# A change to a kernel

A Trainium2 kernel in Tile. Each change is traced through the code before it is run; then its result is given, and at the end why.

## The inputs

From the reference program:

~~~python
D_MODEL = 1024
BATCH = 1
SEQ = 512
DEPTH = 2
HEAD_DIM = 64
ROPE_DIM = HEAD_DIM // 4
ROPE_THETA = 500000.0
Q_BLOCK = 128
NEG_INF = -1e30
RMS_EPS = 1e-6
NSA_HEADS = 4
NSA_CMP_LEN = 32
NSA_CMP_STRIDE = 16
NSA_CMP_HIDDEN = 128
NSA_SEL_LEN = 64
NSA_SEL_TOPK = 16
NSA_WINDOW = 512
NSA_FORCE_SCORE = 1e4
DIL_PATTERNS = ((128, 1), (512, 4), (2048, 16))
DIL_HEADS_PER_GROUP = 2
DIL_HEADS = DIL_HEADS_PER_GROUP * len(DIL_PATTERNS)
FOX_HEADS = 6
D_FF = 2816
NSA_Q_W = NSA_HEADS * HEAD_DIM
NSA_KV_W = 6 * HEAD_DIM
NSA_GATE_W = 3 * NSA_HEADS
DIL_W = DIL_HEADS * HEAD_DIM
DIL_OUT_W = DIL_HEADS_PER_GROUP * HEAD_DIM
FOX_W = FOX_HEADS * HEAD_DIM
IN_WIDTHS = (NSA_Q_W, NSA_KV_W, NSA_GATE_W, 3 * DIL_W, 3 * FOX_W, FOX_HEADS, 3 * D_MODEL)
IN_COLS = sum(IN_WIDTHS)
kernel_name = 'hybrid_nsa_dilated_fox_macaron_block'
_drawn_inputs = setup_inputs
def setup_inputs(seed: int = 0) -> dict:
    key = jax.random.key(seed)
    ks = jax.random.split(key, 17)
    L, D = DEPTH, D_MODEL
    def nrm(k, shape, scale):
        return jax.random.normal(k, shape, jnp.float32) * scale
    return {
        'x': nrm(ks[0], (BATCH, SEQ, D), 1.0),
        'c': nrm(ks[1], (BATCH, D), 1.0),
        'ada_w': nrm(ks[2], (L, D, 9 * D), 0.5 * D ** -0.5),
        'ada_b': nrm(ks[3], (L, 9 * D), 0.02),
        'norm_g': 1.0 + nrm(ks[4], (L, 3, D), 0.05),
        'final_norm_g': 1.0 + nrm(ks[5], (D,), 0.05),
        'ffn_w_in': nrm(ks[6], (L, 2, D, 2 * D_FF), D ** -0.5),
        'ffn_w_out': nrm(ks[7], (L, 2, D_FF, D), D_FF ** -0.5),
        'mix_w_in': nrm(ks[8], (L, D, IN_COLS), D ** -0.5),
        'nsa_cmp_pe': nrm(ks[9], (L, 2, NSA_CMP_LEN, HEAD_DIM), 0.1),
        'nsa_cmp_w1': nrm(ks[10], (L, 2, NSA_CMP_LEN * HEAD_DIM, NSA_CMP_HIDDEN), (NSA_CMP_LEN * HEAD_DIM) ** -0.5),
        'nsa_cmp_w2': nrm(ks[11], (L, 2, NSA_CMP_HIDDEN, HEAD_DIM), NSA_CMP_HIDDEN ** -0.5),
        'fox_f_bias': jax.random.uniform(ks[12], (L, FOX_HEADS), jnp.float32, 1.0, 6.0),
        'br_w_nsa': nrm(ks[13], (L, NSA_Q_W, D), NSA_Q_W ** -0.5),
        'br_w_dil': nrm(ks[14], (L, DIL_OUT_W, D), DIL_OUT_W ** -0.5),
        'br_w_fox': nrm(ks[15], (L, FOX_W, D), FOX_W ** -0.5),
        'mix_w_out': nrm(ks[16], (L, D, D), D ** -0.5),
    }
def setup_inputs(seed=0):
    import zlib
    import numpy as np
    out = dict(_drawn_inputs(seed))
    spreads = {}
    factors = {'ada_b': 2.703, 'norm_g': 3.174, 'nsa_cmp_pe': 8.0}
    for name, (base, spread) in spreads.items():
        noise = np.random.default_rng([zlib.crc32(name.encode()), seed]).standard_normal(out[name].shape)
        drawn = base * np.exp(spread * noise) if base else spread * noise
        out[name] = jnp.asarray(drawn.astype(out[name].dtype))
    for name, factor in factors.items():
        out[name] = (out[name] * factor).astype(out[name].dtype)
    return out
~~~

## The kernel

This version passes the check below. Parts that the changes do not touch are left out, as marked.

~~~python
from contextlib import ExitStack
import numpy as np
import concourse.bass as bass
import concourse.tile as tile
from concourse import mybir
# ... lines 6 to 12 stand in the diff
P = 128
D = 1024
S = 512
L = 2
FF = 2816
NK = D // P
NT = S // P
NF = FF // P
HF = NF // 2
NEG = -1e30
EPS = 1e-6
SCALE = 0.125
# ... lines 25 to 28 left out
def _constants():
# ... lines 30 to 44 left out
    oneh = np.zeros((P, 6))
    oneh[np.arange(6), np.arange(6)] = oneh[32 + np.arange(6), np.arange(6)] = 1.0
# ... lines 47 to 49 left out
    at, off = {}, 0
    for k, v in cols.items():
        at[k] = (off, off + v.shape[1])
# ... lines 53 to 56 left out
SW = 4 * 274
def f32(ap):
    return ap.bitcast(F32)
# ... lines 60 to 80 left out
    br_b,
    br_c,
    mix_out,
    out,
):
    nc = tc.nc
    V, A, G, T = nc.vector, nc.scalar, nc.gpsimd, nc.tensor
# ... lines 88 to 93 stand in the diff
    ps_s = ctx.enter_context(tc.tile_pool(name="ps_s", bufs=2, space=bass.MemoryType.PSUM))
    ps_t = ctx.enter_context(tc.tile_pool(name="ps_t", bufs=2, space=bass.MemoryType.PSUM))
    ps_o = ctx.enter_context(tc.tile_pool(name="ps_o", bufs=2, space=bass.MemoryType.PSUM))
    def g(dt=F32, name="g", tag="g"):
        return gen.tile([P, 512], dt, tag=tag, name=name, bufs=BUFS[tag])
    def st(cols=4, name="st"):
        return small.tile([P, cols], F32, tag=f"st{cols}", name=name, bufs=12)
    def bank(pool, tag):
        return pool.tile([P, 512], F32, tag=tag, name=tag)
    def mm():
        return bank(ps_mm, "mm")
    def ss():
        return bank(ps_s, "s")
    def tt():
        return bank(ps_t, "t")
    now = [0.0]
    def mul(o, w, x, start, stop):
        T.matmul(o, w, x, start=start, stop=stop)
        now[0] += max(256, o.free_size()) / 2400
    def tpose(o, x):
        T.transpose(o, x, ident)
        now[0] += 0.11
    def sub(o, a, b):
        V.tensor_tensor(o, a, b, ALU.subtract)
    def split(hi, lo, src):
        A.copy(hi, src)
        sub(lo, src, f32(hi))
    cst = keep.tile([P, _NCONST], F32, name="cst")
    nc.sync.dma_start(cst, consts)
    def C(name):
# ... lines 124 to 130 stand in the diff
    nc.sync.dma_start(cond, c_row.to_broadcast([P, D]))
    A.activation(cond, cond, AF.Silu)
    ng = keep.tile([P, L * 3 * NK], F32, name="ng")
# ... lines 134 to 141 stand in the diff
        hi = slabs.tile([P, SW], F32R, tag="hi", name="hi", bufs=4)
        lo = slabs.tile([P, SW], F32R, tag="lo", name="lo", bufs=4)
        split(hi[:, :cols], lo[:, :cols], raw[:, :cols])
        return hi, lo
    def wk(slab_, k):
        return slab_[0][:, k * P : k * P + P], slab_[1][:, k * P : k * P + P]
    mods = []
    for l in range(L):
        m = keep.tile([P, 72], F32, name=f"mod{l}")
        b = keep.tile([P, 72], F32, name=f"adab{l}")
        nc.sync.dma_start(b, ada_b[l])
        for j in (1, 4, 7):
            V.tensor_scalar(b[:, j * 8 : j * 8 + 8], b[:, j * 8 : j * 8 + 8], 1.0, None, ALU.add)
        mods.append((m, b))
    def ada(l, j, k):
        m, b = mods[l]
        raw = slabs.tile([P, SW], F32, tag="raw", name="raw", bufs=3)
        nc.sync.dma_start(raw[:, :D], ada_w[l, j, k])
        col = slice(j * 8 + k, j * 8 + k + 1)
        V.scalar_tensor_tensor(raw[:, :D], raw[:, :D], 1.0, cond, ALU.mult, ALU.mult, accum_out=m[:, col])
        if j % 3 == 0:
            V.tensor_tensor(m[:, col], m[:, col], b[:, col], ALU.add)
        elif j % 3 == 1:
            gi = (l * 3 + j // 3) * NK + k
            V.scalar_tensor_tensor(m[:, col], m[:, col], b[:, col], ng[:, gi : gi + 1], ALU.add, ALU.mult)
        else:
            V.tensor_scalar(m[:, col], m[:, col], b[:, col], 0.5, ALU.add, ALU.mult)
    def do(jobs, n=1):
        for _ in range(min(n, len(jobs))):
            ada(*jobs.pop(0))
    def mod(l, j, k):
        return mods[l][0][:, j * 8 + k : j * 8 + k + 1]
    HALVES = (slice(0, 256), slice(256, 512))
    ALL = (slice(0, 512),)
    def square(acc, k, cs):
        if k == 0:
            A.activation(acc[:, cs], h[k][:, cs], AF.Square)
        else:
# ... lines 180 to 187 stand in the diff
        ms = st(4, "ms")
# ... lines 189 to 210 stand in the diff
            mul(ps, wh, xh, i == 0, False)
            mul(ps, wh, xl, False, False)
            mul(ps, wl, xh, False, i == n - 1)
            yield 0
# ... lines 215 to 249 stand in the diff
            def load(f):
                i = f - half * HF
                tag = "st" if i < 7 else "y"
                hid.append((g(F32R, "hh", tag), g(F32R, "hl", tag)))
                do(jobs)
                return slab(w_in[l, s, f, 0]), slab(w_in[l, s, f, 1])
            def act(f, cs, pg, pu):
                hi, lo = hid[f - half * HF]
                v = g(name="v")[:, : cs.stop - cs.start]
                A.activation(v, pg, AF.Silu)
                V.tensor_tensor(v, v, pu, ALU.mult)
# ... lines 261 to 275 stand in the diff
                ps = mm(), mm()
                for o, x in zip(ps, sl):
                    fm(o, parts([wk(x, k) for k in range(NK)], n))
                act(f, ALL[0], *ps)
            def weights(d):
# ... lines 281 to 289 stand in the diff
            wh, wl = (x[:, (k % 4) * ncols : (k % 4 + 1) * ncols] for x in sl[k // 4])
            mul(ps[:, :ncols], xh[:, tok], wh, k == 0, False)
            mul(ps[:, :ncols], xh[:, tok], wl, False, False)
            mul(ps[:, :ncols], xl[:, tok], wh, False, k == NK - 1)
            yield 0
    def tm_slabs(l, ci, ncols):
        return [slab(w_tm[l, ci, i][:, : 4 * ncols], 4 * ncols) for i in range(2)]
    def tm_chunk(nx, l, ci, ncols, evac):
        sl = tm_slabs(l, ci, ncols)
        for t in range(NT):
            ps = mm()
            yield from tm_steps(ps, sl, nx, t, ncols)
            evac(t, ps)
    def tm_tile():
        return gen.tile([P, NT, 4, 64], F32, tag="tm", name="tm", bufs=2)
    def rope(tm, nh):
# ... lines 306 to 321 left out
        ps = bank(ps_t, "t")
# ... lines 323 to 329 left out
    def q_stacks(ps, perm=False):
# ... lines 331 to 340 left out
    def k_pair(ps, perm=False):
        ds = []
        for e in range(2):
            src = vp(ps[64 * e : 64 * e + 64], perm)
            d, k2 = g(F32R, "kd", "st"), g(F32R, "k2", "st")
            for o in range(2):
                rows = slice(64 * o, 64 * o + 64)
# ... lines 348 to 351 left out
    def scores(o, q, qs, k, ks):
        mul(o, q[:, qs], k[0][:, ks], True, False)
        mul(o, q[:, qs], k[1][:, ks], False, True)
    def maxadd(o, s, m, acc, first=None):
        V.tensor_tensor_reduce(o, s, m, 1.0, -3.0e38 if first is None else first, ALU.add, ALU.max, acc)
    def negate(mx):
        nb = st(4, "nb")
        V.tensor_scalar(nb[:, : mx.shape[-1]], mx, -SCALE, None, ALU.mult)
        return nb
    def pv(o, v, ph, pl, start, stop):
        mul(o, v, ph, start, False)
        mul(o, v, pl, False, stop)
    def halves(y, ps, e, vo=lambda x: x, vi=lambda x: x):
        tmp = g(name="tmp")
        n = ps.shape[-1]
        A.copy(tmp[0:64, :n], ps[64:128])
        V.tensor_tensor(vo(y[64 * e : 64 * e + 64]), vi(ps[0:64]), vi(tmp[0:64, :n]), ALU.add)
    def vtile():
        return gen.tile([P, NT, 2, 2, 64], F32R, tag="v", name="v", bufs=4)
    def v_evac(v, t, src):
        split(v[:, t, :, 0, :], v[:, t, :, 1, :], src.rearrange("p (h d) -> p h d", d=64))
    def vs(v, t, hh):
        return v[:, t, hh, :, :]
# ... lines 375 to 383 stand in the diff
                if wait is None:
                    active.remove(step)
                else:
                    step[1] = now[0] + wait
                continue
            if filler is None:
                i = next((i for i, f in enumerate(fillers) if f[0]() <= now[0]), None)
                filler = None if i is None else fillers.pop(i)[1]
            if filler is not None:
# ... lines 393 to 403 stand in the diff
        def after(*names):
            return lambda: max([ready.get(x, 1e9) for x in names], default=0.0)
        def copier(tm):
            def evac(t, ps):
                A.copy(tm[:, t], ps[:, :256].rearrange("p (h d) -> p h d", d=64))
            return evac
        def proj(src, out):
            sl = slab(src)
            ps = mm()
            yield from fm_steps(ps, parts([wk(sl, k) for k in range(NK)], nx))
            out(ps)
        def v_transposed(src, perm):
            pt = tt()
            for t in range(NT):
                tpose(pt[:, t * P : t * P + P], src[:, t * P : t * P + P])
            v = vtile()
# ... lines 420 to 443 stand in the diff
        gf = small.tile([P, NT, 18], F32, tag="gf", name="gf", bufs=2)
        def evac_b(t, ps):
            v_evac(vn, t, ps[:, :128])
            v_evac(vd0, t, ps[:, 128:256])
            A.copy(gf[:, t, :], ps[:, 256:274])
        for _ in tm_chunk(nx, l, 2, 274, evac_b):
            pass
        gate = small.tile([P, NT, 12], F32, tag="gate", name="gate", bufs=2)
        A.activation(gate, gf[:, :, 0:12], AF.Tanh, scale=0.5)
        V.tensor_scalar(gate, gate, 0.5, 0.5, ALU.mult, ALU.add)
        w2 = small.tile([P, 3, 64], F32, tag="w2", name="w2", bufs=1)
        nc.sync.dma_start(w2, cmp_w2[l])
        w2h = small.tile([P, 3, 64], F32R, tag="w2h", name="w2h", bufs=1)
        w2l = small.tile([P, 3, 64], F32R, tag="w2l", name="w2l", bufs=1)
        split(w2h, w2l, w2)
        pe = small.tile([P, 2, 16], F32, tag="pe", name="pe", bufs=2)
# ... lines 460 to 481 left out
        def compress():
# ... lines 483 to 485 left out
            for j in range(2):
                ph = ss()
                for half in range(2):
                    sl = slab(cmp_w1[l, j, half])
# ... lines 490 to 495 left out
                hid = small.tile([P, 32], F32, tag="hid", name="hid", bufs=2)
# ... lines 497 to 526 left out
        qst, kn = [], {}
        def nsa_stacks():
            kn[1] = k_dup(transposed(tmk, 0, dup=True))
            yield 2
            kn[2] = k_dup(transposed(tmk, 1, dup=True))
            qst.extend(q_stacks(transposed(tmq, 0)))
            yield 2
            qst.extend(q_stacks(transposed(tmq, 2)))
            mark("nsa", 2)
# ... lines 536 to 541 left out
        def ot_done(i):
# ... lines 543 to 546 left out
            qs = slice(i * P, (i + 1) * P)
# ... lines 548 to 558 left out
        def nsa_cmp(i):
            qs = slice(i * P, (i + 1) * P)
            ps = ss()
            for hd in range(4):
                scores(ps[:, hd * 32 : hd * 32 + 32], qst[hd], qs, kc, slice(0, 32))
            pc = small.tile([P, 4, 32], F32, tag="pc", name="pc", bufs=2)
            V.tensor_tensor(
                pc,
                ps[:, :128].rearrange("p (h n) -> p h n", n=32),
                C("cmp")[:, i * 32 : i * 32 + 32].unsqueeze(1).to_broadcast([P, 4, 32]),
                ALU.add,
            )
            mx, den = st(4, "mx"), st(4, "den")
            V.tensor_reduce(mx, pc, AX.X, ALU.max)
            V.tensor_tensor(pc, pc, mx.unsqueeze(2).to_broadcast([P, 4, 32]), ALU.subtract)
            A.activation(pc, pc, AF.Exp, scale=SCALE)
            V.tensor_reduce(den, pc, AX.X, ALU.add)
            V.reciprocal(den, den)
            V.tensor_tensor(den, den, gate[:, i, 0:12:3], ALU.mult)
            if i == 0:
                V.tensor_scalar(den, den, C("valid"), None, ALU.mult)
            V.tensor_tensor(pc, pc, den.unsqueeze(2).to_broadcast([P, 4, 32]), ALU.mult)
            yield 5
            pt = tt()
            tpose(pt[:, :P], pc)
            pth, ptl = g(F32R, "pth"), g(F32R, "ptl")
            split(pth[:, :P], ptl[:, :P], pt[:, :P])
            yield 2
            ot, n, first = ot_of(i)
            for hd in range(4):
                cols = slice(hd * P, hd * P + P)
                pv(ot[:, cols], vcm[0][:, hd], pth[:, :P], ptl[:, :P], first, n == 1 and hd == 3)
            ots[i][2] = False
            ot_done(i)
        def nsa_unit(i, br):
            qs = slice(i * P, (i + 1) * P)
            N = (i + 1) * P
            mx = st(4, "mx")
# ... lines 597 to 611 stand in the diff
            normalise(units, den)
            yield 4 + 0.7 * (i + 1)
# ... lines 614 to 620 stand in the diff
            yield from pv_steps(range(i + 1), turn, lambda j, x: nsa_pv(i, br, j, x))
        def nsa_pv(i, br, j, x):
            ot, n, first = ot_of(i)
            pv(ot, vs(vn, j, br - 1), *x, first, n == 1)
# ... lines 625 to 638 stand in the diff
        def dil_proj(gi):
            tmd[gi] = tm_tile()
            yield from tm_chunk(nx, l, 3 + gi, 256, copier(tmd[gi]))
            rope(tmd[gi], 4)
            do(jobs)
            if gi:
                src = g(name="vsrc")
                yield from proj(w_fm[l, gi - 1], lambda ps: A.copy(vw(src, True), vp(ps, True)))
                vd[gi] = v_transposed(src, True)
            mark(f"dp{gi}", 2)
        def dil_stacks(gi):
            q = q_stacks(transposed(tmd[gi], 0), perm=gi > 0)
            dst[gi] = q, k_pair(transposed(tmd[gi], 2), perm=gi > 0)
            og[gi] = [g(name="og"), 2]
            mark(f"ds{gi}", 4)
            yield 0
        def dil_end(gi):
            og[gi][1] -= 1
            if og[gi][1] == 0:
                mark(f"dil{gi}", 2)
        def dil0(e):
            qd, kd = dst[0][0][e], dst[0][1][e]
            mx = st(4, "mx")
# ... lines 662 to 675 stand in the diff
            V.reciprocal(den, den)
            normalise(units, den)
# ... lines 678 to 692 stand in the diff
                       b == 0, b == n - 1)
            yield from pv_steps(range(NT), turn, use)
            halves(og[0][0], ot, e)
            dil_end(0)
        def dil_unit(gi, e):
            if gi == 0:
                yield from dil0(e)
                return
            qd, kd = dst[gi][0][e], dst[gi][1][e]
            ps = ss()
            for r in range(4):
# ... lines 704 to 717 stand in the diff
            normalise(units, den)
            yield 6
            pt = tt()
            for r in range(4):
                tpose(pt[:, r * P : r * P + P], p3[:, r])
            th, tl = g(F32R, "pth"), g(F32R, "ptl")
            split(th, tl, pt)
            yield 1.5
            ot = bank(ps_o, "o")
            for r in range(4):
                rs = slice(r * P, r * P + P)
                pv(ot[:, rs], vs(vd[gi], r, e), th[:, rs], tl[:, rs], True, True)
            halves(og[gi][0], ot, e, vo=lambda x: x.rearrange("p (a r) -> p r a", r=4),
                   vi=lambda x: x.rearrange("p (r a) -> p r a", r=4))
            dil_end(gi)
        yb = []
        def dil_merge():
# ... lines 735 to 744 left out
            for gi in range(3):
                pt = tt()
# ... lines 747 to 771 left out
        cums, vfx, fst, fy = [], {}, {}, {}
        yc = {}
        def fox_v(ci):
# ... lines 775 to 780 left out
            else:
                src = g(name="vsrc")
                yield from proj(w_fm[l, 2], lambda ps: A.copy(src, ps))
                vfx[2] = v_transposed(src, False)
            mark(f"fv{ci}", 2)
        def fox_cum():
            fb = small.tile([6, 1], F32, tag="fb", name="fb", bufs=2)
            nc.sync.dma_start(fb, fox_b[l])
            pf = tt()
            for t in range(NT):
                tpose(pf[0:6, t * P : t * P + P], gf[:, t, 12:18])
            z, e_, cum = g(name="z"), g(name="e"), g(name="cum")
            z, e_, cum = z[0:6], e_[0:6], cum[0:6]
            A.activation(z, pf[0:6], AF.Identity, bias=fb)
            A.activation(e_, z, AF.Abs)
            A.activation(e_, e_, AF.Exp, scale=-1.0)
            A.activation(e_, e_, AF.Ln, bias=1.0)
# ... lines 798 to 804 stand in the diff
            mark("cum", 8)
            yield 0
        def fox_proj(pair):
            box = []
            yield from proj(w_fm[l, 3 + 2 * pair], lambda ps: box.append(q_stacks(ps)))
            yield from proj(w_fm[l, 4 + 2 * pair], lambda ps: box.append(k_pair(ps)))
            fst[pair] = box
            fy[pair] = [g(name="y"), 2]
# ... lines 813 to 844 stand in the diff
            yield 7
            ot = bank(ps_o, "o")
# ... lines 847 to 853 stand in the diff
                return th, tl
            def use(j, x):
                cs = slice(j * P, S)
                pv(ot[:, cs], vs(vfx[pair], j, e), x[0][:, cs], x[1][:, cs], j == 0, j == NT - 1)
            yield from pv_steps(range(NT), turn, use)
            y = fy[pair]
# ... lines 860 to 865 left out
        acc, brs = {}, {}
        def gate_a(d):
            x = g(name="acc", tag="y")
            yield from proj(w_mg[l, 0, d], lambda ps: A.activation(x, ps, AF.Tanh, scale=0.5))
# ... lines 870 to 872 left out
        def branch_a(half):
            sl = slab(br_a[l, half])
# ... lines 875 to 878 left out
        def branch(q, d):
            if q == 1:
                if d == 0:
                    brs[q] = slab(br_b[l])
                ws, ys = [wk(brs[q], d)], [yb]
            else:
                if d % 2 == 0:
                    brs[q] = slab(br_c[l, d // 2], 6 * P)
                ws, ys = [wk(brs[q], (d % 2) * 3 + k) for k in range(3)], [yc[p] for p in range(3)]
            x = g(name="mg")
            yield from proj(w_mg[l, q, d], lambda ps: A.activation(x, ps, AF.Tanh, scale=0.5))
            ps = mm()
            yield from fm_steps(ps, parts(ws, ys))
            V.scalar_tensor_tensor(x, x, 1.0, ps, ALU.add, ALU.mult)
            V.tensor_tensor(acc[d], acc[d], x, ALU.add)
            do(jobs)
            if q == 2:
                tag = "st" if d < 7 else "g"
                hi, lo = g(F32R, "mh", tag), g(F32R, "ml", tag)
                split(hi, lo, acc[d])
# ... lines 899 to 916 stand in the diff
        fillers += [(after("dil0", *nsa_end), fox_v(0))]
        fillers += [(after(*nsa_end, *(f"ga{d}" for d in range(NK))), branch_a(half)) for half in range(2)]
        fillers += [(after("dil1"), fox_proj(0)), (after("dil2"), fox_proj(1))]
# ... lines 920 to 945 stand in the diff
            nc.sync.dma_start(out[k][:, cs], o)
def _tiles(w, width):
    k, n = w.shape
    return w.reshape(k // P, P, n // width, width).transpose(2, 1, 0, 3).reshape(n // width, P, -1)
def _layout(x, c, ada_w, ada_b, norm_g, final_norm_g, ffn_w_in, ffn_w_out, mix_w_in, nsa_cmp_pe,
            nsa_cmp_w1, nsa_cmp_w2, fox_f_bias, br_w_nsa, br_w_dil, br_w_fox, mix_w_out):
    a = {"consts": _CONST}
    a["xT"] = x[0].T.reshape(NK, P, S)
    a["c_row"] = c.reshape(1, D)
    a["ada_w"] = ada_w.transpose(0, 2, 1).reshape(L, 9, NK, P, D)
    a["ada_b"] = ada_b.reshape(L, 72, P).transpose(0, 2, 1)
    a["norm_g"] = norm_g.reshape(L * 3 * NK, P).T
    a["fin_g"] = final_norm_g.reshape(NK, P).T
# ... lines 959 to 966 left out
    dq, dk, dv, fq, fk, fv = 652, 1036, 1420, 1804, 2188, 2572
# ... lines 968 to 998 left out
def kernel(**inputs):
# ... lines 1000 to 1003 left out
    for name, a in arrays.items():
        feed[f"in_{name}_dram"] = a
        args.append(nc.dram_tensor(f"in_{name}_dram", a.shape, mybir.dt.from_np(a.dtype), kind="ExternalInput").ap())
    args.append(nc.dram_tensor("out_0_dram", (NK, P, S), F32, kind="ExternalOutput").ap())
# ... lines 1008 to 1011 left out
~~~

## The check

Each version is built for the chip and then run in the instruction-level simulator with its race detector on. The run must end, and the outputs must be finite and agree with the reference within bounds. A version can fail by a data race, a semaphore race, a deadlock, NaN or inf, wrong values, a read of memory that it has not written, or a refusal by the build. The simulator fills memory that was never written with NaN and refuses most reads of bytes that still belong to an earlier tile. Tile gives a tile its slot at its first write; tiles of one tag take their slots in the order in which the code first writes them, while other ready work may be reordered; a deadlock over slots is found when the kernel is built. The race detector takes semaphore waits and drains, with what follows from them, as order. Queue order serves between TensorE's matmuls and transposes, except in the row-tile case below; on another engine it does not order a compute instruction's write after an earlier compute instruction's read, whatever the distance. It also counts as data races, when nothing orders them, two engines on one PSUM bank and 32-partition quadrant, reads included; two matmuls from different row tiles of one tiling mode into one bank and quadrant; and two Pool instructions in which different Q7 cores both read or both write the same 16 partitions, the cores being counted from each operand's start partition. A wait on an engine's compute instruction covers its earlier compute instructions. Most reads of SBUF or PSUM bytes last written under another tensor's name are refused, padding included.

## Change 1, to the kernel above

~~~diff
--- before.py
+++ after.py
@@ -6,7 +6,7 @@
 from concourse._compat import with_exitstack
 F32 = mybir.dt.float32
 F32R = mybir.dt.float32r
-BUFS = {"g": 14, "st": 14, "y": 14}
+BUFS = {"g": 14, "st": 14, "y": 14, "h": 8}
 AF = mybir.ActivationFunctionType
 ALU = mybir.AluOpType
 AX = mybir.AxisListType
@@ -88,6 +88,7 @@
     ctx.enter_context(tc.manual_schedule(engines={mybir.EngineType.PE}))
     keep = ctx.enter_context(tc.tile_pool(name="keep", bufs=1))
     slabs = ctx.enter_context(tc.tile_pool(name="slabs", bufs=2))
+    dram = ctx.enter_context(tc.tile_pool(name="dram", bufs=1, space=bass.MemoryType.DRAM))
     gen = ctx.enter_context(tc.tile_pool(name="gen", bufs=1))
     small = ctx.enter_context(tc.tile_pool(name="small", bufs=1))
     ps_mm = ctx.enter_context(tc.tile_pool(name="ps_mm", bufs=2, space=bass.MemoryType.PSUM))
@@ -124,7 +125,7 @@
         a, b = _AT[name]
         return cst[:, a:b]
     ident = C("ident")
-    h = [keep.tile([P, S], F32, name=f"h{k}") for k in range(NK)]
+    h = [g(name="h", tag="h") for _ in range(NK)]
     for k in range(NK):
         nc.sync.dma_start(h[k], xT[k])
     cond = keep.tile([P, D], F32, name="cond")
@@ -134,8 +135,8 @@
     nc.sync.dma_start(ng, norm_g)
     fg = keep.tile([P, NK], F32, name="fg")
     nc.sync.dma_start(fg, fin_g)
-    oneh = keep.tile([38, 6], F32R, name="oneh")
-    A.copy(oneh, C("oneh")[0:38])
+    oneh = keep.tile([P, 6], F32R, name="oneh")
+    A.copy(oneh, C("oneh"))
     def slab(src, cols=8 * P):
         raw = slabs.tile([P, SW], F32, tag="raw", name="raw", bufs=3)
         nc.sync.dma_start(raw[:, :cols], src)
@@ -180,8 +181,8 @@
             sq = g(name="sq")
             A.activation(sq[:, cs], h[k][:, cs], AF.Square)
             V.tensor_tensor(acc[:, cs], acc[:, cs], sq[:, cs], ALU.add)
-    def rstd_rows(acc, hf):
-        ps = bank(ps_s, "s")
+    def stat(acc, hf):
+        ps = bank(ps_o, "o")
         for t in range(2):
             c0 = (2 * hf + t) * P
             T.matmul(ps[:, t : t + 1], acc[:, c0 : c0 + P], C("ones"), start=True, stop=True)
@@ -189,22 +190,39 @@
         V.tensor_scalar(ms[:, :2], ps[:, :2], 1.0 / D, EPS, ALU.mult, ALU.add)
         rs = st(4, "rs")
         G.tensor_tensor(rs[:, :2], ms[:, :2], C("mhalf")[:, :2], ALU.pow)
-        pr = bank(ps_t, "t")
-        for t in range(2):
-            T.transpose(pr[:, t * P : (t + 1) * P], rs[:, t : t + 1].to_broadcast([P, P]), ident)
-        return pr[:, :256]
-    def norm(l, j, acc):
-        nh = [gen.tile([P, S], F32R, tag="nh", name="nh", bufs=NK) for _ in range(NK)]
-        nl = [gen.tile([P, S], F32R, tag="nl", name="nl", bufs=NK) for _ in range(NK)]
-        for hf, cs in enumerate(HALVES):
-            pr = rstd_rows(acc, hf)
+        return rs
+    def rows(rs):
+        pr = tt()
+        for i, x in enumerate(rs):
+            for t in range(2):
+                c0 = (2 * i + t) * P
+                T.transpose(pr[:, c0 : c0 + P], x[:, t : t + 1].to_broadcast([P, P]), ident)
+        return pr[:, : 256 * len(rs)]
+    def norm_tiles():
+        return [
+            (gen.tile([P, S], F32R, tag="nh", name="nh", bufs=NK), gen.tile([P, S], F32R, tag="nl", name="nl", bufs=NK))
+            for _ in range(NK)
+        ]
+    def norm(l, j, n, pr, cs, k):
+        u = g(name="u")[:, : cs.stop - cs.start]
+        V.scalar_tensor_tensor(u, h[k][:, cs], mod(l, 3 * j + 1, k), pr, ALU.mult, ALU.mult)
+        b = mod(l, 3 * j, k)
+        hi, lo = n[k]
+        A.activation(hi[:, cs], u, AF.Identity, bias=b)
+        V.scalar_tensor_tensor(lo[:, cs], u, b, f32(hi[:, cs]), ALU.add, ALU.subtract)
+    def norm_first(l, j, nrm, run):
+        acc, pr = nrm
+        n = norm_tiles()
+        for k in range(NK):
+            norm(l, j, n, pr, HALVES[0], k)
+        rs = []
+        def second():
+            pr = rows(rs)
             for k in range(NK):
-                u = g(name="u")[:, :256]
-                V.scalar_tensor_tensor(u, h[k][:, cs], mod(l, 3 * j + 1, k), pr, ALU.mult, ALU.mult)
-                b = mod(l, 3 * j, k)
-                A.activation(nh[k][:, cs], u, AF.Identity, bias=b)
-                V.scalar_tensor_tensor(nl[k][:, cs], u, b, f32(nh[k][:, cs]), ALU.add, ALU.subtract)
-        return nh, nl
+                norm(l, j, n, pr, HALVES[1], k)
+        run(n, 0, {1: lambda: rs.append(stat(acc, 1)), 4: second})
+        run(n, 1, {})
+        return n
     def fm_steps(ps, parts):
         n = len(parts)
         for i, (wh, wl, xh, xl) in enumerate(parts):
@@ -215,35 +233,40 @@
     def fm(ps, parts):
         for _ in fm_steps(ps, parts):
             pass
-    def side_by_side(gens):
+    def side_by_side(gens, hooks={}):
         gens = list(gens)
+        k = 0
         while gens:
             gens = [x for x in gens if next(x, None) is not None]
+            if k in hooks:
+                hooks[k]()
+            k += 1
     def parts(ws, xs, cs=ALL[0]):
         return [(*w, x[0][:, cs], x[1][:, cs]) for w, x in zip(ws, xs)]
     def residual(l, j, weights, xs, last, jobs):
         acc = g(name="acc", tag="y") if last else None
-        ds = list(range(NK))
-        for cs, d in [(ALL[0], d) for d in ds[:-2]] + [(cs, d) for cs in HALVES for d in ds[-2:]]:
-            if cs.start == 0:
-                ws = weights(d)
-                if d == NK - 2:
-                    held = {}
-                if d >= NK - 2:
-                    held[d] = ws
-            else:
-                ws = held[d]
+        todo = [(ALL[0], d) for d in range(NK - 2)] + [(cs, d) for cs in HALVES for d in range(NK - 2, NK)]
+        held = {}
+        pr = None
+        for i, (cs, d) in enumerate(todo):
+            if d not in held:
+                held[d] = weights(d)
             ps = mm()
             o = ps[:, : cs.stop - cs.start]
-            fm(o, parts(ws, xs, cs))
+            final = last and i == len(todo) - 1
+            if final:
+                rs = stat(acc, 0)
+            for k, _ in enumerate(fm_steps(o, parts(held[d], xs, cs))):
+                if final and k == len(xs) - 3:
+                    pr = rows([rs])
             V.scalar_tensor_tensor(h[d][:, cs], o, mod(l, 3 * j + 2, d), h[d][:, cs], ALU.mult, ALU.add)
             if last:
                 square(acc, d, cs)
             do(jobs)
-        return acc
-    def ffn(l, s, acc, jobs, first=False):
+        return acc, pr
+    def ffn(l, s, nrm, jobs, first=False):
         j = 0 if s == 0 else 2
-        n = list(zip(*norm(l, j, acc)))
+        n = None
         for half in range(2):
             hid = []
             fs = list(range(half * HF, half * HF + HF))
@@ -261,15 +284,25 @@
                 split(hi[:, cs], lo[:, cs], v)
             if half == 0:
                 sl = [load(f) for f in (0, 1)]
-                for cs in ALL if first else HALVES:
-                    w = cs.stop - cs.start
-                    ps = [x[:, :w] for x in (mm(), mm(), ss(), ss())]
+                def run(n, hf, hooks):
+                    cs = ALL[0] if hf is None else HALVES[hf]
+                    ps = [x[:, : cs.stop - cs.start] for x in (mm(), mm(), ss(), ss())]
                     side_by_side(
-                        fm_steps(o, parts([wk(x, k) for k in range(NK)], n, cs))
-                        for o, x in zip(ps, (*sl[0], *sl[1]))
+                        (fm_steps(o, parts([wk(x, k) for k in range(NK)], n, cs)) for o, x in zip(ps, (*sl[0], *sl[1]))),
+                        hooks,
                     )
                     act(0, cs, ps[0], ps[1])
                     act(1, cs, ps[2], ps[3])
+                if first:
+                    n = norm_tiles()
+                    pr = rows([stat(nrm[0], hf) for hf in range(2)])
+                    for k in range(NK):
+                        ada(l, 1, k)
+                        ada(l, 0, k)
+                        norm(l, j, n, pr, ALL[0], k)
+                    run(n, None, {})
+                else:
+                    n = norm_first(l, j, nrm, run)
                 fs = fs[2:]
             for f in fs:
                 sl = load(f)
@@ -281,9 +314,9 @@
                 a = slab(w_out[l, s, half, d, :, : 6 * P], 6 * P)
                 b = slab(w_out[l, s, half, d, :, 6 * P :], 5 * P)
                 return [wk(a, k) for k in range(6)] + [wk(b, k) for k in range(5)]
-            acc = residual(l, j, weights, hid, half == 1, jobs)
+            nrm = residual(l, j, weights, hid, half == 1, jobs)
         do(jobs, len(jobs))
-        return acc
+        return nrm
     def tm_steps(ps, sl, nx, t, ncols):
         tok = slice(t * P, (t + 1) * P)
         for k, (xh, xl) in enumerate(nx):
@@ -375,9 +408,11 @@
     def interleave(mains, fillers, width):
         mains, fillers = list(mains), list(fillers)
         active, filler = [], None
+        def fits(need):
+            return len(active) < width and all(sum(a[2][i] for a in active) + need[i] <= 8 for i in range(2))
         while mains or active or fillers or filler:
-            while mains and len(active) < width and mains[0][0]() <= now[0]:
-                active.append([mains.pop(0)[1], now[0]])
+            while mains and mains[0][0]() <= now[0] and fits(mains[0][2]):
+                active.append([mains[0][1], now[0], mains.pop(0)[2]])
             step = next((a for a in active if a[1] <= now[0]), None)
             if step:
                 wait = next(step[0], None)
@@ -393,11 +428,10 @@
                 if next(filler, None) is None:
                     filler = None
                 continue
-            now[0] = min([a[1] for a in active] + [f[0]() for f in mains[:1] + fillers])
+            times = [a[1] for a in active] + [f[0]() for f in mains[:1] + fillers]
+            now[0] = min(x for x in times if x > now[0])
             assert now[0] < 1e9
-    def mixing(l, acc_sq, jobs):
-        nh, nl = norm(l, 1, acc_sq)
-        nx = list(zip(nh, nl))
+    def mixing(l, nrm, jobs):
         ready = {}
         def mark(name, lag):
             ready[name] = now[0] + lag
@@ -420,24 +454,30 @@
             for t in range(NT):
                 v_evac(v, t, pt[:, t * P : t * P + P])
             return v
-        def softmax_rows(units, mx, bias_of=None):
+        def softmax_rows(units, mx):
             den = st(4, "den")
             nb = negate(mx)
-            for i, (p_, w) in enumerate(units):
-                A.activation(p_[:, :w], p_[:, :w], AF.Exp, bias=nb[:, i : i + 1], scale=SCALE,
-                             accum_out=den[:, i : i + 1])
+            for i, x in enumerate(units):
+                A.activation(x, x, AF.Exp, bias=nb[:, i : i + 1], scale=SCALE, accum_out=den[:, i : i + 1])
             return den
         def normalise(units, r):
-            for i, (p_, w) in enumerate(units):
-                G.tensor_scalar(p_[:, :w], p_[:, :w], r[:, i : i + 1], 1.0, ALU.mult, ALU.mult)
+            for i, x in enumerate(units):
+                G.tensor_scalar(x, x, r[:, i : i + 1], 1.0, ALU.mult, ALU.mult)
+        def ptile():
+            return g(name="p", tag="h")
         tmq, tmk = tm_tile(), tm_tile()
         sl = [tm_slabs(l, 0, 256), tm_slabs(l, 1, 256)]
-        for ts in ((0, 1), (2, 3)):
+        def run(n, hf, hooks):
             ps = [mm(), mm(), ss(), ss()]
-            jobs4 = [(c, t) for t in ts for c in range(2)]
-            side_by_side(tm_steps(o, sl[c], nx, t, 256) for o, (c, t) in zip(ps, jobs4))
-            for o, (c, t) in zip(ps, jobs4):
+            which = [(c, t) for t in (2 * hf, 2 * hf + 1) for c in range(2)]
+            side_by_side((tm_steps(o, sl[c], n, t, 256) for o, (c, t) in zip(ps, which)), hooks)
+            for o, (c, t) in zip(ps, which):
                 copier((tmq, tmk)[c])(t, o)
+        nx = norm_first(l, 1, nrm, run)
+        away = []
+        for k in range(NK):
+            away.append(dram.tile([P, S], F32, tag=f"h{k}", name=f"h{k}"))
+            nc.sync.dma_start(away[k], h[k])
         rope(tmk, 3)
         rope(tmq, 4)
         vn, vd0 = vtile(), vtile()
@@ -597,15 +637,14 @@
             units = []
             per = 512 // N
             for hd in range(4):
+                c = slice((hd % per) * N, (hd % per) * N + N)
                 if hd % per == 0:
                     if hd >= 2 * per:
-                        yield 0.6
-                    ps = ss()
-                o = ps[:, (hd % per) * N : (hd % per) * N + N]
-                scores(o, qst[hd], qs, kn[br], slice(0, N))
-                p_ = g(name="p")
-                maxadd(p_[:, :N], o, C("causal")[:, S - N : S], mx[:, hd : hd + 1])
-                units.append((p_, N))
+                        yield 1.0
+                    ps, p_ = ss(), ptile()
+                scores(ps[:, c], qst[hd], qs, kn[br], slice(0, N))
+                maxadd(p_[:, c], ps[:, c], C("causal")[:, S - N : S], mx[:, hd : hd + 1])
+                units.append(p_[:, c])
             den = softmax_rows(units, mx)
             V.reciprocal(den, den)
             V.tensor_tensor(den, den, gate[:, i, br:12:3], ALU.mult)
@@ -614,7 +653,7 @@
             def turn(j):
                 pt = tt()
                 for hd in range(4):
-                    tpose(pt[:, hd * P : hd * P + P], units[hd][0][:, j * P : j * P + P])
+                    tpose(pt[:, hd * P : hd * P + P], units[hd][:, j * P : j * P + P])
                 th, tl = g(F32R, "pth"), g(F32R, "ptl")
                 split(th, tl, pt)
                 return th, tl
@@ -625,14 +664,11 @@
             ots[i][2] = False
             ot_done(i)
         def pv_steps(js, turn, use):
-            held = []
             for j in js:
-                held.append((j, turn(j)))
-                if len(held) == 2:
-                    yield 1.0
-                    use(*held.pop(0))
-            yield 1.5
-            use(*held.pop(0))
+                x = turn(j)
+                yield 1.5
+                use(j, x)
+                yield 0
         lse = small.tile([P, 3, NT, 2], F32, tag="lse", name="lse", bufs=1)
         den_all = small.tile([P, 3, NT, 2], F32, tag="dena", name="dena", bufs=1)
         og, vd, tmd, dst = {}, {0: vd0}, {}, {}
@@ -662,14 +698,13 @@
             units = []
             for i in range(NT):
                 if i % 2 == 0:
-                    ps = ss()
+                    ps, p_ = ss(), ptile()
                 lo = max(0, i - 1)
                 N = (i + 1 - lo) * P
-                o = ps[:, (i % 2) * 256 : (i % 2) * 256 + N]
-                scores(o, qd, slice(i * P, (i + 1) * P), kd, slice(lo * P, (i + 1) * P))
-                p_ = g(name="p")
-                maxadd(p_[:, :N], o, C("dil0")[:, 256 - N : 256], mx[:, i : i + 1])
-                units.append((p_, N))
+                c = slice((i % 2) * 256, (i % 2) * 256 + N)
+                scores(ps[:, c], qd, slice(i * P, (i + 1) * P), kd, slice(lo * P, (i + 1) * P))
+                maxadd(p_[:, c], ps[:, c], C("dil0")[:, 256 - N : 256], mx[:, i : i + 1])
+                units.append(p_[:, c])
             V.tensor_scalar(lse[:, 0, :, e], mx, SCALE, None, ALU.mult)
             den = softmax_rows(units, mx)
             V.tensor_copy(den_all[:, 0, :, e], den)
@@ -678,15 +713,15 @@
             yield 6
             ot = bank(ps_o, "o")
             def turn(i):
-                n = units[i][1] // P
+                n = min(2, i + 1)
                 pt = tt()
                 for b in range(n):
-                    tpose(pt[:, b * P : b * P + P], units[i][0][:, b * P : b * P + P])
+                    tpose(pt[:, b * P : b * P + P], units[i][:, b * P : b * P + P])
                 th, tl = g(F32R, "pth"), g(F32R, "ptl")
                 split(th[:, : n * P], tl[:, : n * P], pt[:, : n * P])
                 return th, tl
             def use(i, x):
-                n = units[i][1] // P
+                n = min(2, i + 1)
                 for b in range(n):
                     cs = slice(b * P, b * P + P)
                     pv(ot[:, i * P : (i + 1) * P], vs(vd[0], max(0, i - 1) + b, e), x[0][:, cs], x[1][:, cs],
@@ -704,14 +739,14 @@
                 rs = slice(r * P, r * P + P)
                 scores(ps[:, rs], qd, rs, kd, rs)
             mask = C("causal")[:, 384:512] if gi == 1 else C("dil2")
-            p_ = g(name="p")
+            p_ = ptile()
             p3 = p_.rearrange("p (r a) -> p r a", r=4)
             V.tensor_tensor(p3, ps.rearrange("p (r a) -> p r a", r=4),
                             mask.unsqueeze(1).to_broadcast([P, 4, P]), ALU.add)
             mx = st(4, "mx")
             V.tensor_reduce(mx, p3, AX.X, ALU.max)
             V.tensor_scalar(lse[:, gi, :, e], mx, SCALE, None, ALU.mult)
-            units = [(p3[:, r], P) for r in range(4)]
+            units = [p3[:, r] for r in range(4)]
             den = softmax_rows(units, mx)
             V.tensor_copy(den_all[:, gi, :, e], den)
             V.reciprocal(den, den)
@@ -798,7 +833,7 @@
             V.scalar_tensor_tensor(z, z, 0.0, e_, ALU.min, ALU.subtract)
             V.tensor_tensor_scan(cum, C("ones")[0:6].to_broadcast([6, S]), z, 0.0, ALU.mult, ALU.add)
             V.tensor_scalar(cum, cum, -1.0 / SCALE, None, ALU.mult)
-            both = small.tile([38, S], F32R, tag="cum", name="cum", bufs=1)
+            both = small.tile([P, S], F32R, tag="cum", name="cum", bufs=1)
             V.memset(f32(both), 0.0)
             split(both[0:6], both[32:38], cum)
             cums.append(both)
@@ -813,32 +848,22 @@
             mark(f"fp{pair}", 5)
         def fox_unit(pair, e):
             hd = 2 * pair + e
-            pb = tt()
-            oh = oneh[:, hd : hd + 1].to_broadcast([38, P])
-            mul(pb, oh, cums[0], True, True)
-            ckb, ckm = g(name="ckb"), g(name="ckm")
-            A.copy(ckb, pb)
-            G.tensor_tensor(ckm.rearrange("p (i a) -> p i a", a=P), ckb.rearrange("p (i a) -> p i a", a=P),
-                            C("causal")[:, 384:512].unsqueeze(1).to_broadcast([P, 4, P]), ALU.add)
-            yield 2
+            oh = oneh[:, hd : hd + 1].to_broadcast([P, P])
             qd, kd = fst[pair][0][e], fst[pair][1][e]
-            mx, m1 = st(4, "mx"), st(4, "m1")
-            units = []
-            for i in range(NT):
-                if i != 1:
-                    if i == 3:
-                        yield 0.7
-                    ps = ss()
+            mx = st(4, "mx")
+            units = [None] * NT
+            for i, c0 in ((0, 0), (2, P), (3, 0), (1, 0)):
+                if c0 == 0:
+                    if i == 1:
+                        yield 1.5
+                    ps, p_ = ss(), ptile()
                 N = (i + 1) * P
-                dg = slice(i * P, N)
-                c0 = P if i == 1 else 0
-                scores(ps[:, c0 : c0 + N], qd, dg, kd, slice(0, N))
-                p_ = g(name="p")
-                if i:
-                    maxadd(p_[:, : i * P], ps[:, c0 : c0 + i * P], ckb[:, : i * P], m1[:, i : i + 1])
-                maxadd(p_[:, dg], ps[:, c0 + i * P : c0 + N], ckm[:, dg], mx[:, i : i + 1],
-                       m1[:, i : i + 1] if i else None)
-                units.append((p_, N))
+                c = slice(c0, c0 + N)
+                mul(ps[:, c], oh, cums[0][:, :N], True, False)
+                mul(ps[:, c], qd[:, i * P : N], kd[0][:, :N], False, False)
+                mul(ps[:, c], qd[:, i * P : N], kd[1][:, :N], False, True)
+                maxadd(p_[:, c], ps[:, c], C("causal")[:, S - N : S], mx[:, i : i + 1])
+                units[i] = p_[:, c]
             den = softmax_rows(units, mx)
             V.reciprocal(den, den)
             normalise(units, den)
@@ -847,7 +872,7 @@
             def turn(j):
                 pt = tt()
                 for i in range(j, NT):
-                    tpose(pt[:, i * P : i * P + P], units[i][0][:, j * P : j * P + P])
+                    tpose(pt[:, i * P : i * P + P], units[i][:, j * P : j * P + P])
                 cs = slice(j * P, S)
                 th, tl = g(F32R, "pth"), g(F32R, "ptl")
                 split(th[:, cs], tl[:, cs], pt[:, cs])
@@ -899,18 +924,20 @@
                 mg.append((hi, lo))
         mg = []
         now_ = after()
-        mains = [(now_, nsa_stacks()), (now_, compress())]
+        mains = [(now_, nsa_stacks(), (0, 2)), (now_, compress(), (0, 6))]
         for i in range(NT):
-            mains += [(after("nsa"), nsa_unit(i, 1)), (after("nsa"), nsa_unit(i, 2)), (after("cmp"), nsa_cmp(i))]
+            need = ((1, 2, 4, 4)[i], 3)
+            mains += [(after("nsa"), nsa_unit(i, 1), need), (after("nsa"), nsa_unit(i, 2), need)]
+            mains += [(after("cmp"), nsa_cmp(i), (0, 3))]
         nsa_end = tuple(f"ya{i}" for i in range(NT))
         for gi in range(3):
-            mains += [(after(f"ds{gi}"), dil_unit(gi, e)) for e in range(2)]
+            mains += [(after(f"ds{gi}"), dil_unit(gi, e), (2 if gi == 0 else 1, 3)) for e in range(2)]
             if gi < 2:
-                mains.insert(len(mains) - 1, (after(f"dp{gi + 1}"), dil_stacks(gi + 1)))
-        mains.append((after("dil0", "dil1", "dil2"), dil_merge()))
-        mains.append((now_, fox_cum()))
+                mains.insert(len(mains) - 1, (after(f"dp{gi + 1}"), dil_stacks(gi + 1), (0, 0)))
+        mains.append((after("dil0", "dil1", "dil2"), dil_merge(), (0, 5)))
+        mains.append((now_, fox_cum(), (0, 3)))
         for p in range(3):
-            mains += [(after("cum", f"fp{p}", f"fv{p // 2}"), fox_unit(p, e)) for e in range(2)]
+            mains += [(after("cum", f"fp{p}", f"fv{p // 2}"), fox_unit(p, e), (3, 3)) for e in range(2)]
         fillers = [(after("nsa"), dil_proj(0)), (after("dp0"), dil_stacks(0)), (after("nsa"), dil_proj(1))]
         fillers += [(after("ds0"), dil_proj(2))]
         fillers += [(now_, gate_a(d)) for d in range(NK)]
@@ -920,26 +947,27 @@
         fillers += [(after("yb"), branch(1, d)) for d in range(NK)]
         fillers += [(after("yc0"), fox_v(1)), (after("yc0"), fox_proj(2))]
         fillers += [(after("yc0", "yc1", "yc2"), branch(2, d)) for d in range(NK)]
-        interleave(mains, fillers, 2)
+        interleave(mains, fillers, 3)
         do(jobs, len(jobs))
         def weights(d):
             sl = slab(mix_out[l, d])
             return [wk(sl, k) for k in range(NK)]
+        for k in range(NK):
+            h[k] = g(name="h", tag="h")
+            nc.sync.dma_start(h[k], away[k])
         return residual(l, 1, weights, mg, True, jobs)
     acc = g(name="acc", tag="y")
     for k in range(NK):
         square(acc, k, ALL[0])
-    for k in range(NK):
-        ada(0, 1, k)
-        ada(0, 0, k)
     def tiles(l, js):
         return [(l, j, k) for j in js for k in range(NK)]
+    nrm = acc, None
     for l in range(L):
-        acc = ffn(l, 0, acc, tiles(0, (2, 3, 4, 5)) if l == 0 else tiles(1, (4, 5)), first=l == 0)
-        acc = mixing(l, acc, tiles(l, (6, 7, 8)))
-        acc = ffn(l, 1, acc, tiles(1, (0, 1, 2, 3)) if l == 0 else [])
+        nrm = ffn(l, 0, nrm, tiles(0, (2, 3, 4, 5)) if l == 0 else tiles(1, (4, 5)), first=l == 0)
+        nrm = mixing(l, nrm, tiles(l, (6, 7, 8)))
+        nrm = ffn(l, 1, nrm, tiles(1, (0, 1, 2, 3)) if l == 0 else [])
     for hf, cs in enumerate(HALVES):
-        pr = rstd_rows(acc, hf)
+        pr = rows([stat(nrm[0], 1)]) if hf else nrm[1]
         for k in range(NK):
             o = g(name="fin")[:, :256]
             V.scalar_tensor_tensor(o, h[k][:, cs], fg[:, k : k + 1], pr, ALU.mult, ALU.mult)
~~~

### Trace

1. The hunks in order.
 - `BUFS` gains `"h": 8`.
 - A DRAM pool `dram` is added, and `h` moves from `keep` to `gen` tag "h". `oneh` grows to 128 rows.
 - `rstd_rows` splits into `stat` (bank "o") and `rows` (bank "t"). `norm` becomes per-k, and `norm_first` is new.
 - `side_by_side` gains hooks, and `residual` issues `stat`/`rows` before and inside its last group.
 - `ffn` gets `run`. `interleave` gets `fits` with two budgets of 8, and its clock step changes.
 - `units` become slices of shared tiles of tag "h". In `mixing`, `h` goes out to `away` and is reloaded.
 - `pv_steps` loses its lookahead. `cum` grows to [128, 512]. `fox_unit` adds the bias by matmul. `mains` carry needs and the width becomes 3. The tail uses `nrm`.

2. Space. Eight [P,512] fp32 tiles leave `keep` (16 KiB per partition) and eight enter `gen` (16 KiB). `oneh` and `cum` gain rows, not bytes per partition. Net growth is zero.

3. Is `h[k]` still needed while score tiles take its slots? `norm_first` emits every read of `h` (half 1 inside `second`). Then `nc.sync.dma_start(away[k], h[k])` is emitted, and `interleave` runs after that. A first `ptile()` write waits for the spill. After `interleave`, `h[k] = g(name="h", tag="h")` is filled whole by DMA from `away[k]` before `residual` updates it. `h` is a list looked up at call time, so `square`, `norm` and `residual` see the new tiles. In layer 1 the only earlier reader under `dram` tag h{k} is layer 0's reload. The spill and reload touch the same tile object, so Tile orders them. Closed.

4. Can tag "h" lock up? Tiles per unit are as follows. `nsa_unit` has N=128, per=4: 1; N=256: 2; N=384, per=1: 4; N=512: 4, matching `(1, 2, 4, 4)[i]`. `dil0` makes one at i=0 and one at i=2, so 2. `dil_unit` makes 1. `fox_unit` makes one at each c0==0: i=0, 3, 1, so 3. `fits` keeps the sum at or below 8, and a generator leaves `active` only after its last read is emitted. Every new tile therefore has a slot free or freed by instructions already written.

5. Width 3 against two "o" banks: could three units hold `ot`? Each bank-holding unit has second need 3, and 3+3+3=9 exceeds 8, so at most two run together. Compress (6) with `nsa_stacks` (2) reaches 8 and shuts out units. Merge (5) admits one further 3. For NSA, mains pop in order, so an unfinished row i must own an active main or be the newest row: two banks at most. `stat` takes "o" only outside `interleave`.

6. `nsa_cmp` starts each head with `first`. If it were first, the start on head 1 would clear head 0's written-bits in that bank, and a later add would overwrite. Can it be first under width 3? It pops after `nsa_unit(i, 1)` and `(i, 2)`, and its need of 3 lets only one other such main be active. One of the two has thus ended, and its `ots[i][2] = False` has been executed. The hazard does not arise.

7. `interleave` clock: `min(x for x in times if x > now[0])` would raise on an empty set. It is reached with no ready active step and no filler. With `active` empty every need fits, so a ready head would have been popped, and a ready filler would have been taken. Remaining times are thus above now. With `active` non-empty its times exceed now. A blocked but ready head is skipped, as it must be.

8. Tag "g" has 14. Units carry at most 8, plus `og` up to 3 and a filler's temporaries. `rope` and `compress` are left out, so the exact peak cannot be formed. The printed units peak at pth, ptl and `tmp`, which matches need 3. `ckb`, `ckm` and every "p" left this tag, and `pv_steps` now holds one pair where it held two. Nothing printed exceeds 14.

9. `fox_unit`. Trip (0,0): columns 0:128. Trip (2,P): N=384, columns 128:512 of the same bank. Trip (3,0): 0:512 in a new bank. Trip (1,0): 0:256 after a yield. Each group is three matmuls, start on the first, finished before the next start in that bank, so clearing bits harms no open sum. The bias matmul takes K=128. `V.memset(f32(both), 0.0)` covers all 128 rows, `split` fills 0:6 and 32:38, and `oneh` is copied from the full constant with ones at those rows and zeros elsewhere. The sum is hi+lo of head hd, the value formerly in `ckb`. `causal[:, S-N:S]` masks the last 128 columns as the diagonal and leaves earlier ones, the same slice that `nsa_unit` uses. All operands are 128 rows, so no row tiles mix.

10. Are unwritten bytes of shared score tiles read? `dil0` i=0 writes 0:128, i=1 writes 256:512, and 128:256 stays unwritten. `n = min(2, i + 1)` gives 1 for i=0, so only 0:128 is read. Fox unit 1 writes 0:256 and `turn(j)` reads it for j=0,1 only (`range(j, NT)`). NSA at N=384 reads j=0..2. The exp and normalise steps work on the written slices. `pth` in fox is written and read over the same `cs`.

11. `residual` order. The todo list ends (half0,6), (half0,7), (half1,6), (half1,7). `stat(acc, 0)` comes before the last group, after all half-0 squares were written. `rows([rs])` falls at k=8 of 11 (or 5 of 8), writing a "t" bank while the open sum sits in "mm". Transposes into another bank clear no bits there. PE order is fixed, and `rs` depends only on earlier work, so PE cannot wait on itself for `rs`.

12. `norm_first`. Half 0 uses the carried `pr`. Hook 1 issues `stat(acc, 1)` after every half-1 square, and hook 4 fills half 1 of `n` from a second "t" bank. `run(n, 0, …)` reads tokens 0..255 only. In mixing, t in (0,1) then (2,3) agrees. `nx` is bound before later closures use it. In the first ffn `rows` of two gives 512 columns, and `ada(l,1,k)`, `ada(l,0,k)` precede each `norm`. Slabs there: four hi/lo held, `ada` takes only "raw", which `split` has released. `scalar_tensor_tensor` has one PSUM input (`pr`), legal on VectorE per the Trainium skill's PSUM page.

13. Tail: half 0 takes `nrm[1]`, half 1 `rows([stat(nrm[0], 1)])`. The last residual has `last` true, so `nrm[1]` is set. `acc` (tag "y") lives until there. "y" holds 8 hidden tiles plus it, under 14.

14. Weighing. No fault follows from the printed lines. The riskiest new access is the reuse of `h`'s eight slots for scores, closed by the spill written before `interleave` and the sum test in `fits`. Residual doubt lies in the "g" peak through the omitted `rope` and `compress`, which would show as a deadlock. The forecast is a pass.

Verdict before the run: it passes the check (chance of passing: 81 in 100).

### Result

The version passed the check.

## Why change 1 passed

A near version deadlocked:

~~~text
DeadlockException: Deadlock detected!
Tile cum_15711 (needed by I-15712, InstMemset from kernel.py::837) is waiting for a slot of tag 'cum' (without tag= or offset=, a tile's tag is its name) of pool 'small' (bufs=1); all of that tag's slots are held by cum_5466.
Tile w2h_13592 (needed by I-13594, InstTensorCopy from kernel.py::120) is waiting for a slot of tag 'w2h' (without tag= or offset=, a tile's tag is its name) of pool 'small' (bufs=1); all of that tag's slots are held by w2h_3347.
[cut]
~~~

From that version to this one:

~~~diff
--- before.py
+++ after.py
@@ -183,5 +183,5 @@
             V.tensor_tensor(acc[:, cs], acc[:, cs], sq[:, cs], ALU.add)
     def stat(acc, hf):
-        ps = ss()
+        ps = bank(ps_o, "o")
         for t in range(2):
             c0 = (2 * hf + t) * P
~~~

The tightest place is hook 1 of `norm_first`. `run(n, 0, …)` takes `mm(), mm(), ss(), ss()`, all four banks of those two pools at `bufs=2`. `side_by_side` calls `stat(acc, 1)` after its second round of matmuls, while all four sums are open. `stat` therefore needs a PSUM bank of another pool. `bank(ps_o, "o")` supplies it: no printed line outside `interleave` leaves an "o" bank in use, and the "t" pool already serves the carried `pr` and the second `rows`.

With `ss()` the matmul of `stat` needs a third "s" bank. Both "s" banks go free only after `act` or `copier` reads sums whose remaining matmuls follow `stat` on PE, whose order the kernel fixes by `manual_schedule`. That is a cycle. The first `ffn` calls `stat` before `run`, so the first place to lock is likely the mixing of layer 0.

The printed message names `cum` and `w2h`, not "s". Likely both are downstream: layer 1's tiles wait for `cum_5466` and `w2h_3347`, whose PE readers lie behind the stuck matmul, while their first writes (the memset and the copy of `w2`) need no PE. The cut part may name "s". The deciding rule, two slots per tag and the written order on PE, comes from the code and the checker's statement of slots.

On a chip. No chip run of this version is shown, and a pass in the simulator leaves that open.

The trace in hindsight. The forecast was right. Step 5 came nearest to the decider with "`stat` takes "o" only outside `interleave`", and step 12 placed hook 1. Neither noted that `run` holds both "mm" and both "s" banks when hook 1 fires, so the one choice that the near version gets wrong was passed without a test. Step 8's list of long-lived "g" tiles omits the `fy` tiles, which `g(name="y")` also puts on that tag. Step 8 left the "g" peak open because `rope` and `compress` are left out, and steps 5 and 6 lean on the unprinted body of `ot_of`. The pass settles the doubt about a slot deadlock on "g" for this build.

To carry over. When a hook issues new PE work between the matmuls of open sums, list the PSUM banks those sums hold and check that the hook's tile comes from a pool with a slot that can free without later PE work.
